# A change to a kernel

A Trainium2 kernel in raw Bass. Each change is traced through the code before it is run; then its result is given, and at the end why.

## The inputs

From the reference program:

~~~python
D_MODEL = 1024
BATCH = 1
SEQ = 256
DEPTH = 2
CONV_DIM = 512
CONV_WIDTH = 3
RET_HEADS = 4
RET_HEAD_DIM = 128
RET_DIM = RET_HEADS * RET_HEAD_DIM
GLA_HEADS = 4
GLA_KEY_HEAD_DIM = 64
GLA_VAL_HEAD_DIM = 128
GLA_KEY_DIM = GLA_HEADS * GLA_KEY_HEAD_DIM
GLA_VAL_DIM = GLA_HEADS * GLA_VAL_HEAD_DIM
GLA_GATE_RANK = 16
GLA_GATE_TAU = 16.0
N_BRANCHES = 3
CHUNK = 64
D_FF = (((8 * D_MODEL + 2) // 3 + 255) // 256) * 256
ROPE_BASE = 10000.0
EPS = 1e-6
IN_COLS = 3 * CONV_DIM + 4 * RET_DIM + 2 * GLA_KEY_DIM + 2 * GLA_VAL_DIM + GLA_GATE_RANK + N_BRANCHES * D_MODEL
GRID_W = 64
CTX_LEN = 256
CONV_K = 31
MLSTM_HEADS = 4
MLSTM_DIM = 1024
MLSTM_HEAD_DIM = MLSTM_DIM // MLSTM_HEADS
MLSTM_CHUNK = 64
M_INIT = -1e30
ATTN_HEADS = 8
ATTN_KV_HEADS = 2
ATTN_GROUP = ATTN_HEADS // ATTN_KV_HEADS
ATTN_HEAD_DIM = 64
ATTN_DIM = ATTN_HEADS * ATTN_HEAD_DIM
KV_DIM = ATTN_KV_HEADS * ATTN_HEAD_DIM
Q_BLOCK = 128
ROPE_THETA = 10000.0
D_FF_2 = 2816
FFN_CONV_K = 3
N_BRANCH = 3
def setup_inputs(seed=0):
    out = dict(first_inputs(seed))
    for name, value in second_inputs(seed + 1).items():
        if name != "x":
            out[name + "_2"] = value
    return out
def setup_inputs(seed=0):
    import zlib
    import numpy as np
    out = dict(_drawn_inputs(seed))
    spreads = {}
    factors = {'ada_b_2': 4.141,
     'norm1_w_2': 8.0,
     'norm2_w_2': 8.0,
     'branch_gate_b_2': 8.0,
     'conv_dw_b_2': 8.0,
     'conv_ln_w_2': 8.0,
     'conv_ln_b_2': 8.0,
     'mlstm_norm_w_2': 8.0,
     'q_norm_w_2': 8.0,
     'k_norm_w_2': 8.0,
     'ffn_conv_b_2': 8.0}
    for name, (base, spread) in spreads.items():
        noise = np.random.default_rng([zlib.crc32(name.encode()), seed]).standard_normal(out[name].shape)
        drawn = base * np.exp(spread * noise) if base else spread * noise
        out[name] = jnp.asarray(drawn.astype(out[name].dtype))
    for name, factor in factors.items():
        out[name] = (out[name] * factor).astype(out[name].dtype)
    return out
~~~

## The kernel

This version passes the check below. Parts that the changes do not touch are left out, as marked.

~~~python
import numpy as np
import concourse.bass as bass
from concourse import mybir
from concourse.alu_op_type import AluOpType as ALU
F32 = mybir.dt.float32
F32R = mybir.dt.float32r
I32 = mybir.dt.int32
ACT = mybir.ActivationFunctionType
AX_X = mybir.AxisListType.X
P = 128
D = 1024
KD = D // P
SEQ = 256
T2 = 2 * SEQ
X_PIECES = 4
CTX, LAT = (0, SEQ), (SEQ, T2)
DEPTH = 2
EPS = 1e-6
CONV = 512
RH, RD = 4, 128
GH, GK, GV = 4, 64, 128
GTAU = 16.0
RANK = 16
FF = 2816
NFF = FF // P
FF_HALF = NFF // 2
CONV_K = 31
PAD = CONV_K // 2
MH, MD = 4, 256
AH, AKV, AD = 8, 2, 64
AG = AH // AKV
GRID_W = 64
M_INIT = -1e30
GLA_LEVELS = [64, 32, 16, 8, 4, 2, 1]
N_LEV = len(GLA_LEVELS) + 2
UNIT = 8
RAW, SPLIT = 3, 4
MODS = 6
ADA_LAYER = MODS * KD
ADA_UNITS = DEPTH * ADA_LAYER
ADA_SLOTS = 6
ADA_COLS = D // 4
GATES = list(range(3 * KD))
POST1, MID1, PRE1 = 3 * KD, 3 * KD + 1, 3 * KD + 2
FFNS = list(range(3 * KD + 3, 3 * KD + 3 + NFF))
POST2, MID2, PRE2 = FFNS[-1] + 1, FFNS[-1] + 2, FFNS[-1] + 3
N_PLACES = PRE2 + 1
def spread(n, places):
    out = [0] * N_PLACES
    for i in range(n):
        out[places[i * len(places) // n]] += 1
    return out
def ada_places(l):
    counts = spread(18, GATES[2:])
    for place, n in ((POST1, 2), (MID1, 2), (PRE1, 2)):
        counts[place] += n
    for place, n in enumerate(spread(20 if l < DEPTH - 1 else 24, FFNS[:NFF - 4])):
        counts[place] += n
    if l < DEPTH - 1:
        counts[POST2] += 2
        counts[MID2] += 2
    assert sum(counts) == ADA_LAYER
    at, n = [], l * ADA_LAYER
    for more in counts:
        at.append(list(range(n, n + more)))
        n += more
    return at
ADA_AT = [ada_places(_l) for _l in range(DEPTH)]
ROWS_AT, TURN_AT, MOD_AT = {}, {}, {}
for _l in range(DEPTH):
    _free = 0
    for _place, _units in enumerate(ADA_AT[_l]):
        for _u in _units:
            if _u % KD == KD - 1 and _place < POST2:
                _next = [p for p in GATES + FFNS if p > _place and p >= _free]
                ROWS_AT[_l, _next[0]] = TURN_AT[_l, _next[1]] = MOD_AT[_l, _next[2]] = _u // KD
                _free = _next[2]
class Tile:
    def __init__(self, name, array, layer, rows, cols):
        self.name, self.array, self.layer, self.rows, self.cols = name, array, layer, rows, cols
        self.k = len(rows)
        self.wide = len(cols) // P
def span(start, n=P):
    return list(range(start, start + n))
def stream_tiles():
    full = list(range(KD))
    out = []
    def put(name, array, layer, cols, rows=None):
        out.append(Tile(name, array, layer, full if rows is None else rows, cols))
    cu, cb, cc, rq, rk, rv, rg, gq, gk, gv, gr, ga, gates = np.cumsum(
        [0, CONV, CONV, CONV, 512, 512, 512, 512, 256, 256, 512, 512, RANK]).tolist()
    for l in range(DEPTH):
        for i in range(2):
            put("gq", "w_in", l, span(gq + i * P))
            put("gk", "w_in", l, span(gk + i * P))
        put("ga", "w_in", l, span(ga, RANK) + [-1] * (P - RANK))
        for h in range(RH):
            put("rq", "w_in", l, span(rq + h * P))
            put("rk", "w_in", l, span(rk + h * P))
        for v in range(2):
            put("rv", "w_in", l, span(rv + 256 * v, 256))
        for v in range(2):
            put("gv", "w_in", l, span(gv + 256 * v, 256))
        for i in range(4):
            put("cu", "w_in", l, span(cu + i * P))
            put("cc", "w_in", l, span(cc + i * P))
# ... lines 107 to 109 left out
        for i in range(4):
            put("gr", "w_in", l, span(gr + i * P))
        for b, name in enumerate(("w_branch_a", "w_branch_b", "w_branch_c")):
            for f in range(KD):
                put("gate", "w_in", l, span(gates + b * D + f * P))
                put("branch", name, l, span(f * P), list(range(4)))
        for f in range(KD):
            put("out", "w_out", l, span(f * P))
        for t in range(NFF):
            put("ffg", "w_ffn_gate", l, span(t * P))
            put("ffu", "w_ffn_up", l, span(t * P))
        for f in range(KD):
            put("ffd", "w_ffn_down", l, span(f * P), list(range(NFF)))
    cu, mq, mk, mv, mo, mg, aq, ak, av, bg = np.cumsum([0, 2 * CONV, D, D, D, D, 16, 512, 128, 128]).tolist()
    pair = [span(j * AD, AD) + span((j + AG) * AD, AD) for j in range(AG)]
# ... lines 125 to 162 left out
def att_steps(l):
    return [(q, j, g, T2 if q >= 2 else SEQ) for q in range(0 if l < DEPTH - 1 else 2, 4)
            for j in range(AG) for g in range(AKV)]
def att_before(l):
    return sum(len(att_steps(i)) for i in range(l))
EARLY = 3
TAPS1 = [0, 6, 11, 16, 21, 26, CONV_K]
def mixer2(l):
    out = [("c", 0), ("c", 1), ("glu", 0), ("c", 2), ("c", 3), ("taps", (0, 0, CONV_K)), ("glu", 2),
           ("q", 0), ("q", 1), ("q", 2), ("q", 3), ("k", 0)]
    fill = [[("v", 0)], [("mg", 0)], [("vturn", 0), ("gturn", 0), ("gate", (0, 0))], [("mq", 0), ("glsg", 0)],
            [("mk", 0)], [("mv", 0)], [("gate", (0, f)) for f in range(1, EARLY)]]
    out.append(("qsq", 0))
    for j in range(AG + 3):
        if j <= AG:
            out.append(("qsum", j))
        if j < AG:
            out.append(("qsq", j + 1))
        if j >= 2:
            out.append(("qrot", j - 2))
        out += fill[j]
        if 1 <= j <= AG + 1:
            out.append(("qscale", j - 1))
        if j:
            out.append(("taps", (2, TAPS1[j - 1], TAPS1[j])))
    out.append(("gsum", 0))
    n = len(att_steps(l)) + 2
    ln_at = {0: 0, 1: 1, 4: 2, 6: 3}
    conv = []
    for f in range(KD + 1):
        if f < KD:
            conv += [("gate", (0, f))] if f >= EARLY + 2 else []
            conv.append(("branch", (0, f)))
        if f:
            conv.append(("merge", (0, f - 1)))
    placed = 0
    for i in range(n):
        out.append(("att", i))
        if i in ln_at:
            out.append(("ln", ln_at[i]))
            out += [("gate", (0, EARLY + ln_at[i]))] if ln_at[i] < 2 else []
        if i > 6:
# ... lines 205 to 207 left out
    def merges(*fs):
        return [(s, (1, f)) for f in fs for s in ("gate", "branch", "merge")]
    out += [("rows", 0)] + merges(0)
    for h in range(MH):
        out += [("mscore", h), ("mmax", (h, 0)), ("em", (h, 0)), ("warg", (h, 0, 0)), ("warg", (h, 0, 1)),
                ("wmul", (h, 0, 0)), ("warg", (h, 0, 2)), ("wmul", (h, 0, 1)), ("wmul", (h, 0, 2))]
        out.append(("mo", h))
        out += [("mv", h)] if h else []
        out += [("acc", (h, 0, 0)), ("warg", (h, 0, 3)), ("acc", (h, 0, 1)), ("wmul", (h, 0, 3)),
# ... lines 217 to 222 left out
        out += [("mq", h + 1)] if h + 1 < MH else [("gate", (2, 1))]
        out.append(("hsq", h))
        out += [("mk", h + 1)] if h + 1 < MH else []
        out.append(("hout", h))
    for f in range(KD):
        out += [("gate", (2, f + 1))] if 1 <= f < KD - 1 else []
        out += [("branch", (2, f)), ("merge", (2, f))]
    return out
TILES = stream_tiles()
N_BLOCKS = sum(t.k * t.wide for t in TILES)
N_UNITS = N_BLOCKS // UNIT
# ... lines 234 to 238 left out
    def put(block):
        nonlocal n
        blocks[n // UNIT, :, n % UNIT, :block.shape[1]] = block
        n += 1
# ... lines 243 to 259 left out
def vector_layout():
    at, out = 0, {}
    def put(name, n):
        nonlocal at
        out[name] = (at, n)
        at += n
# ... lines 266 to 273 left out
    for l in range(DEPTH):
# ... lines 275 to 284 left out
        put(("k_norm_w_2", l), 1)
        put(("ffn_conv_w_2", l), 3 * 2 * NFF)
        put(("ffn_conv_b_2", l), 2 * NFF)
        put(("ada_b_2", l), 6 * KD)
    put("c", 2 * KD)
    return out, at
VEC, N_VEC = vector_layout()
def pack_vectors(inputs):
    vec = np.zeros((P, N_VEC), np.float32)
    def columns(a):
        return np.ascontiguousarray(a.reshape(-1, P).T)
# ... lines 296 to 311 left out
CONST_PARTS = [("ones", P), ("ident", P), ("rot_ret", P), ("rot_att", P), ("upto", P), ("from", P),
               ("one64", P), ("cos_ax", SEQ), ("sin_ax", SEQ), ("head_row", MH * P), ("inv_freq", 1)]
CONST = {}
for _name, _n in CONST_PARTS:
    CONST[_name] = (sum(n for _, n in CONST_PARTS[:len(CONST)]), _n)
N_CONST = sum(n for _, n in CONST_PARTS)
N_DECAY = RH * 3 * P
def constants():
    c = np.zeros((P, N_CONST), np.float32)
    def at(name):
        return c[:, CONST[name][0]:CONST[name][0] + CONST[name][1]]
    p, n = np.arange(P)[:, None], np.arange(P)[None, :]
    at("ident")[:] = p == n
    def rotation(half):
        r = np.zeros((P, P), np.float32)
        for base in range(0, P, 2 * half):
            for i in range(half):
                r[base + half + i, base + i] = -1.0
                r[base + i, base + half + i] = 1.0
        return r
# ... lines 332 to 342 left out
    at("cos_ax")[:] = np.tile(np.cos(ang).T, (4, 1))
    at("sin_ax")[:] = np.tile(np.sin(ang).T, (4, 1))
# ... lines 345 to 347 left out
    at("inv_freq")[:, 0] = np.tile((10000.0 ** (-np.arange(half, dtype=np.float32) / half)).astype(np.float32), 2)
    decay = np.zeros((P, RH, 3, P), np.float32)
    for h in range(RH):
        log_g = np.log(1.0 - 2.0 ** (-5.0 - h))
        for b, off in enumerate((0, P, 0)):
            diff = n + off - p
            decay[:, h, b, :] = np.where(diff >= 0, np.exp(log_g * np.maximum(diff, 0)), 0.0)
    masks = np.zeros((P, len(GLA_LEVELS) + 1, P), np.int32)
    for i, m in enumerate(GLA_LEVELS):
        masks[:, i, :] = (p // (2 * m) == n // (2 * m)) & (p % (2 * m) < m) & (n % (2 * m) >= m)
    masks[:, -1, :] = p == n
    return c, decay.reshape(P, N_DECAY), masks.reshape(P, -1)
class Expect:
    def __init__(self, engine):
        self.engine, self.seen = engine, {}
    def need(self, sem, more=1):
        self.seen[sem.name] = self.seen.get(sem.name, 0) + more
        self.engine.wait_ge(sem, self.seen[sem.name])
    def later(self, sem, more):
        self.seen[sem.name] = self.seen.get(sem.name, 0) + more
        return self.seen[sem.name]
class Chain:
    def __init__(self, engine, sem):
        self.engine, self.sem, self.n = engine, sem, 0
    def do(self, instruction):
        instruction.then_inc(self.sem, 1)
        self.n += 1
        return self.n
    def settle(self, n=None):
        self.engine.wait_ge(self.sem, self.n if n is None else n)
FEW, MANY = [0, 1], [0, 1, 3, 4, 5, 6, 7]
class Place:
    def __init__(self):
        self.first_out, self.first_block, self.outs = [], [], []
        self.bank, self.before, last_out = [], [], {}
        out = block = 0
        for t in TILES:
            self.first_out.append(out)
            self.first_block.append(block)
            n = 1
            if t.wide == 2:
                n = 2 if t.array == "w_in" else T2 // P
            self.outs.append(n)
            pool = MANY if t.name in ("fa", "fg", "fd") or t.array == "w_out_2" else FEW
            for i in range(out, out + n):
                at = pool[(pool.index(self.bank[-1]) + 1) % len(pool)] if i and self.bank[-1] in pool else pool[0]
                self.bank.append(at)
                self.before.append(last_out.get(at, 0))
                last_out[at] = i + 1
            out += n
            block += t.k * t.wide
        self.free, ends = [None] * N_UNITS, 0
        for i, t in enumerate(TILES):
            b0, b1 = self.first_block[i], self.first_block[i] + t.k * t.wide
            for u in range(b0 // UNIT, (b1 - 1) // UNIT + 1):
# ... lines 403 to 409 left out
PLACE = Place()
FFN2_AT = [next(i for i, t in enumerate(TILES) if t.name == "fa" and t.layer == l) for l in range(DEPTH)]
def load_order():
    tile_of = {}
    for i, t in enumerate(TILES):
        if t.array == "w_in" or t.array in ("w_branch_a", "w_branch_b", "w_branch_c", "w_out") or t.name in ("ffu", "ffd"):
            tile_of.setdefault((t.layer, t.name), []).append(i)
    def unit_after(i):
        return (PLACE.first_block[i] + TILES[i].k * TILES[i].wide - 1) // UNIT - 1
    order = [(n - RAW - SPLIT, 0, n) for n in range(N_UNITS)]
    for l in range(DEPTH):
        def at(place):
            if place in GATES:
                return unit_after(tile_of[l, "branch"][place])
            if place < FFNS[0]:
                return unit_after(tile_of[l, "out"][KD - 1])
            if place in FFNS:
                return unit_after(tile_of[l, "ffu"][place - FFNS[0]])
            return unit_after(tile_of[l, "ffd"][KD - 1])
# ... lines 429 to 433 left out
LOADS = load_order()
def mixer_stack_kernel(nc, stream, vectors, consts, decay, gla_masks, positions, x_in, ctx_in, out):
    names = set()
    class Region:
        def __init__(self, start, size):
            self.at, self.end = start, start + size
        def put(self, name, shape, dtype=F32):
            size = 4 * int(np.prod(shape[1:]))
            size += -size % 32
            assert self.at + size <= self.end, (name, self.at + size - self.end)
            assert name not in names
            names.add(name)
            t = nc.alloc_sbuf_tensor_at(name, shape, dtype, offset=self.at)
            self.at += size
            return t
        def view(self):
            return Region(self.at, self.end - self.at)
        def part(self, size):
            self.at += size
            assert self.at <= self.end
            return Region(self.at - size, size)
# ... lines 455 to 473 left out
    RY = sbuf.part(8 * NFF * SEQ)
    RE = sbuf.view()
# ... lines 476 to 574 left out
    def c_(name):
        return cst[:, CONST[name][0]:CONST[name][0] + CONST[name][1]]
    def v_(name, l, i=0, n=1):
        return vec[:, VEC[name, l][0] + i:VEC[name, l][0] + i + n]
    ident, ones = c_("ident"), c_("ones")
    def query_squares(j):
        return pt_sb[:, 0, :] if j % 2 else a_sq[:, :]
    def query_roots(j):
        return p_sb[:, 0, :] if j % 2 else sd[:, :]
    def gate_rows(b, f):
        return wgt[:, f, :] if b == 0 and f < EARLY else gate_sb[:, f % 2, :]
    banks = [nc.alloc_psum_tensor(f"bank{i}", [P, T2], F32) for i in range(8)]
    STAT, X = banks[2], banks[3:8]
    def sem(name):
        return nc.alloc_semaphore(name)
# ... lines 590 to 598 left out
    tile_done = sem("tile_done")
    tile_out = sem("tile_out")
# ... lines 601 to 659 left out
    def spans(direction, tile, c0):
        own = tile * P
        if direction == 0:
            lo = max(own, c0)
            return [(lo, T2)], own if own >= c0 else None
        if tile < 2:
            if c0:
                return [(SEQ, T2)], None
            return ([(0, T2)] if tile == 1 else [(0, P), (SEQ, T2)]), own
        return [(SEQ, own + P)], own
    ORDER = {0: [0, 1, 2, 3], 1: [1, 0, 3, 2]}
    def hull(ranges):
        return ranges[0][0], ranges[-1][1]
    with nc.Block() as block:
# ... lines 674 to 681 left out
            def load(unit):
                if unit >= RAW:
                    sp.wait_ge(lo_ready, unit - RAW + 1)
                sp.dma_start(raw[:, unit % RAW, :], stream[ADA_UNITS + unit]).then_inc(raw_loaded[unit % RAW], 16)
            def load_modulation(unit):
                l, i, slot = unit // ADA_LAYER, unit % ADA_LAYER, unit % ADA_SLOTS
                if i >= ADA_SLOTS:
                    sp.wait_ge(ada_used, unit - ADA_SLOTS + 1)
                else:
                    sp.wait_ge(y_rows, 2 * RH * l + (RH if slot < ADA_SLOTS - 1 else 2 * RH))
                    sp.wait_ge(gla_o_out, GH * (l + 1))
                sp.dma_start(ada_raw[slot], stream[unit].rearrange("p (a n) -> p a n", n=SEQ))\
                    .then_inc(ada_loaded[slot], 16)
# ... lines 695 to 711 left out
        def _(pool):
            step = RAW * SPLIT
            def low_part(unit, ordinal):
                pool.wait_ge(hi_ready, ordinal)
                nc.gpsimd.tensor_tensor(w_lo[:, unit % SPLIT, :], raw[:, unit % RAW, :], w_hi[:, unit % SPLIT, :],
                                        ALU.subtract).then_inc(lo_ready, 1)
            with pool.Fori(0, N_UNITS // step) as i:
                for j in range(step):
                    low_part(j, i * step + (j + 1))
            for unit in range(N_UNITS // step * step, N_UNITS):
                low_part(unit, unit + 1)
        @block.tensor
        def _(pe):
            E = Expect(pe)
            at = {"tile": 0, "unit": -1, "stat": 0, "rows": 0}
            def wait_unit(u):
                if u > at["unit"]:
                    pe.wait_ge(lo_ready, u + 1)
                    at["unit"] = u
            def bank_of(n):
                if PLACE.before[n]:
                    pe.wait_ge(tile_out, PLACE.before[n])
                return banks[PLACE.bank[n]]
            def product(x_hi, x_lo, c0, c1, count=1, fresh=None, late=None, more=1):
                for i_tile in range(count):
                    t, n, b = TILES[at["tile"]], PLACE.first_out[at["tile"]], PLACE.first_block[at["tile"]]
                    acc = bank_of(n)[:, c0:c1]
                    for k in range(t.k):
# ... lines 740 to 749 left out
                        if k == t.k - 1:
                            last.then_inc(tile_done, 1)
                        elif i == UNIT - 1:
                            last.then_inc(unit_used, 1)
                    at["tile"] += 1
            def values(first, count=1):
                for _ in range(count):
                    t, n, b = TILES[at["tile"]], PLACE.first_out[at["tile"]], PLACE.first_block[at["tile"]]
                    for i in range(PLACE.outs[at["tile"]]):
                        acc = bank_of(n + i)[:, 0:2 * P]
                        c = first + i * P
                        for k in range(t.k):
# ... lines 762 to 766 left out
                            last = nc.tensor.matmul(acc, h_lo[:, k, c:c + P], wh, start=False, stop=k == t.k - 1)
                        last.then_inc(tile_done, 1)
                    at["tile"] += 1
            def row_sum(i, n, row, c0, c1, weights=ones):
                E.need(sq_ready)
                if i == 0:
                    if at["stat"]:
                        E.need(std_ready)
                    at["stat"] += 1
                last = nc.tensor.matmul(STAT[:, c0:c1], weights, row, start=i == 0, stop=i == n - 1)
                if i == n - 1:
                    last.then_inc(stat_ready, 1)
            def last_rows_sum(c0, c1):
                row_sum(0, 2, work[:, 0, c0:c1], c0, c1)
                E.need(sq_tile, KD)
                nc.tensor.matmul(STAT[:, c0:c1], ones, work[:, KD - 1, c0:c1], start=False, stop=True)\
                    .then_inc(stat_ready, 1)
            def norm_sum(k, c0, c1):
                row_sum(k, KD, work[:, k, c0:c1], c0, c1)
            def norm_sums(c0, c1):
                for k in range(KD):
                    norm_sum(k, c0, c1)
            def projected(x_hi, x_lo, c0, c1, cols, fresh, more=1):
                product(x_hi, x_lo, c0, c1, KD, fresh=fresh, more=more)
                last_rows_sum(*cols)
            def modulation_unit(unit):
                part, k, slot = unit // KD, unit % KD, unit % ADA_SLOTS
                acc = X[1 + part % 3]
                pe.wait_ge(ada_loaded[slot], 16 * (unit // ADA_SLOTS + 1))
                if unit == 0:
                    pe.wait_ge(silu_c_ready, 1)
                if k == 0 and part >= 3:
                    pe.wait_ge(ada_rows_out, part - 2)
                for j in range(4):
                    last = nc.tensor.matmul(acc[32 * j:32 * j + 2, 0:ADA_COLS], silu_c[:, k, :], ada_raw[slot][:, j, :],
                                            start=k == 0, stop=k == KD - 1)
                last.then_inc(ada_used, 1)
            def turn_modulation(part):
                pe.wait_ge(ada_rows_out, part + 1)
                pe.wait_ge(gla_o_out, GH * (part // MODS + 1))
                if part:
                    pe.wait_ge(mod_ready, part)
                for j in range(2):
                    last = nc.tensor.transpose(X[4][:, j * P:(j + 1) * P], ada_rows[:, j * P:(j + 1) * P], ident)
                last.then_inc(ada_turned, 1)
            def modulation_at(l, place):
                for unit in ADA_AT[l][place]:
                    modulation_unit(unit)
                if (l, place) in TURN_AT:
                    turn_modulation(TURN_AT[l, place])
            pe.wait_ge(ones_loaded, 16)
            c0, c1 = LAT
            for l in range(DEPTH):
                norm_sums(c0, c1)
                if l:
                    modulation_at(l - 1, PRE2)
                pe.wait_ge(cst_loaded, 16)
                outs = {}
# ... lines 825 to 911 left out
                product(y1_hi, y1_lo, 0, SEQ, KD, fresh=merged_ready)
                modulation_at(l, POST1)
                last_rows_sum(c0, c1)
                modulation_at(l, MID1)
                norm_sums(c0, c1)
                modulation_at(l, PRE1)
                for t in range(NFF):
                    product(h_hi, h_lo, c0, c1, 2, fresh=None if t else h_ready)
                    modulation_at(l, FFNS[t])
                product(hid_hi, hid_lo, 0, SEQ, KD, fresh=ff_ready)
                modulation_at(l, POST2)
                last_rows_sum(c0, c1)
                modulation_at(l, MID2)
            for l in range(DEPTH):
                c0 = 0 if l < DEPTH - 1 else SEQ
# ... lines 927 to 931 left out
                for step, i in mixer2(l):
# ... lines 933 to 969 left out
                    elif step == "gsum":
                        E.need(lsg_ready)
                        for t in range(4):
                            for d in range(2):
# ... lines 974 to 977 left out
                                else:
                                    parts = [(j, "ones") for j in (0, 1, *range(t + 1, 4))] + [(t, "from")]
                                for n, (j, name) in enumerate(parts):
                                    last = nc.tensor.matmul(X[4][:, (2 * t + d) * MH:(2 * t + d + 1) * MH], c_(name),
                                                            lsg[:, j, 8 * d + MH:8 * d + 2 * MH], start=n == 0,
# ... lines 983 to 1088 left out
        def _(act):
            E = Expect(act)
            C = Chain(act, act_chain)
            at = {"tile": 0, "unit": 0}
            def split_through(u):
                while at["unit"] <= min(u, N_UNITS - 1):
                    n = at["unit"]
                    act.wait_ge(raw_loaded[n % RAW], 16 * (n // RAW + 1))
                    if n >= SPLIT:
                        kind, count = PLACE.free[n - SPLIT]
                        act.wait_ge(tile_done if kind == "tile" else unit_used, count)
                    nc.scalar.activation(w_hi[:, n % SPLIT, :], raw[:, n % RAW, :], ACT.Copy).then_inc(hi_ready, 1)
                    at["unit"] += 1
            def next_tile():
                i = at["tile"]
                first, t = PLACE.first_block[i], TILES[i]
                last = (first + t.k * t.wide - 1) // UNIT
                split_through(first // UNIT + SPLIT - 1 if t.wide == 2 else last + SPLIT - 1)
                at["tile"] += 1
                return PLACE.first_out[i]
            def take(dst, c0, c1, func=ACT.Copy, scale=1.0, bias=0.0):
                n = next_tile()
                E.need(tile_done)
                src = banks[PLACE.bank[n]][:dst.shape[0], c0:c1]
                if len(dst.shape) == 3:
                    src = src.rearrange("p (s n) -> p s n", n=SEQ)
                nc.scalar.activation(dst, src, func, bias=bias, scale=scale).then_inc(tile_out, 1)
            def take_values(dst, v):
                n = next_tile()
                for i in range(PLACE.outs[at["tile"] - 1]):
                    E.need(tile_done)
                    nc.scalar.activation(dst[:, i, v * 2 * P:(v + 1) * 2 * P], banks[PLACE.bank[n + i]][:, 0:2 * P],
                                         ACT.Copy).then_inc(tile_out, 1)
            def square(k, src, c0, c1, done):
                nc.scalar.activation(work[:, k, c0:c1], src[:, k, c0:c1], ACT.Square).then_inc(done, 1)
            def squares_of_x(c0, c1, updated=True):
                for k in range(KD):
                    if updated:
                        E.need(x_ready)
                    else:
                        act.wait_ge(x_loaded[k * X_PIECES // KD], 16)
                    square(k, xs, c0, c1, sq_ready)
            def root(c0, c1, n, dst=sd):
                nc.scalar.preload_act_table(ACT.Sqrt)
                E.need(stat_ready)
                nc.scalar.activation(dst[:, c0:c1], STAT[:, c0:c1], ACT.Sqrt, bias=eps[:, 0:1], scale=1.0 / n)\
                    .then_inc(std_ready, 1)
            def split_norm(c0, c1):
                for k in range(KD):
                    E.need(norm_rows)
                    nc.scalar.activation(h_hi[:, k, c0:c1], work[:, k, c0:c1], ACT.Copy).then_inc(hi_done, 1)
            def split_shifted(n, l, c0):
                for k in range(KD):
                    E.need(norm_rows)
                    for i in range(c0 // SEQ, 2):
                        part = slice(i * SEQ, (i + 1) * SEQ)
                        last = nc.scalar.activation(h_hi[:, k, part], work[:, k, part], ACT.Identity,
                                                    bias=mod[:, l, 3 * n * KD + k, i:i + 1])
                    last.then_inc(hi_done, 1)
            def take_rows(x0, x1):
                c0, c1 = LAT
                for f in range(KD):
                    n = next_tile()
                    E.need(tile_done)
                    src = banks[PLACE.bank[n]][:, x0:x1]
                    nc.scalar.activation(work[:, f, c0:c1], src, ACT.Square).then_inc(sq_tile, 1)
                    nc.scalar.activation(mix[:, f, c0:c1], src, ACT.Copy).then_inc(tile_out, 1)
            def square_update(c0, c1, next_norm):
                for f in range(KD + 1):
                    if next_norm and f:
                        act.wait_ge(tile_out, n + 1)
                        square(f - 1, xs, c0, c1, sq_tile)
                    if f < KD:
                        n = next_tile()
                        E.later(tile_done, 1)
            E.need(eps_ready)
            c0, c1 = LAT
            for l in range(DEPTH):
                squares_of_x(c0, c1, updated=l > 0)
                root(c0, c1, D)
                split_through(0)
                split_norm(c0, c1)
                def split_y(b, rows):
                    E.need(y_rows)
                    nc.scalar.activation(y1_hi[:, b, :], rows, ACT.Copy).then_inc(y_hi_done, 1)
                def square_heads(o, i):
                    nc.scalar.activation(o_sq[:, i, :], o[:, 2 * i:2 * i + 2, :], ACT.Square).then_inc(sq_ready, 1)
                for step, i in MIX1:
                    if step == "g":
                        for j in range(2):
                            take(gqk[:, 0, j, :], c0, c1, scale=GK ** -0.5)
                            take(gqk[:, 1, j, :], c0, c1)
                        take(ga_t[:, :], c0, c1)
                    elif step == "r":
                        take(rq_raw[:, i, 0, :], c0, c1, scale=RD ** -0.5)
                        take(rq_raw[:, i, 1, :], c0, c1)
                    elif step == "rv":
                        take_values(rv, i)
                    elif step == "gv":
                        take_values(gv, i)
                    elif step == "c":
                        if i >= 2:
                            act.wait_ge(conv_used, 4 * l + i - 1)
                        for j in range(3):
                            take(conv_in[:, i % 2, j, :], c0, c1)
                    elif step == "rg":
                        for j in range(RH):
                            take(silu_r[:, j, :], c0, c1, ACT.Silu)
                    elif step == "gr":
                        for j in range(GH):
                            take(silu_g[:, j, :], c0, c1, ACT.Silu)
                    elif step == "logit":
                        act.wait_ge(vec_loaded, 16)
                        E.need(logit_done)
                        for j in range(2):
                            last = nc.scalar.activation(logit[:, j, :], X[0][:, j * SEQ:(j + 1) * SEQ], ACT.Identity,
                                                        bias=v_("gla_b_a", l, j))
                        last.then_inc(logit_out, 1)
                        act.wait_ge(logit_out, l + 1)
                        C.do(nc.scalar.activation(gdec[:, :, :], logit[:, :, :], ACT.Abs))
                        C.settle()
# ... lines 1210 to 1239 left out
                def merged(f):
                    E.need(merged_rows)
                    nc.scalar.activation(y1_hi[:, f, :], mix[:, f, c0:c1], ACT.Copy).then_inc(merged_hi, 1)
                for b in range(3):
                    for f in range(KD):
                        if b or f >= 2:
                            act.wait_ge(merge_used, 3 * KD * l + KD * b + f - 1)
                        take(gate1[:, f % 2, :], c0, c1, ACT.Tanh, scale=0.5)
                        take(branch1[:, f % 2, :], 0, SEQ, scale=0.5)
# ... lines 1249 to 1266 left out
                split_norm(c0, c1)
                for t in range(NFF):
                    take(ff_g[:, t % 2, :], c0, c1, ACT.Silu)
                    take(ff_u[:, t % 2, :], c0, c1)
# ... lines 1271 to 1273 left out
                E.need(ff_rows)
                nc.scalar.activation(hid_hi[:, NFF - 1, :], ff_p[:, (NFF - 1) % 2, :], ACT.Copy).then_inc(ff_hi, 1)
                take_rows(0, SEQ)
                root(c0, c1, D)
            act.wait_ge(mod_ready, MODS * DEPTH)
            act.wait_ge(ctx_loaded, 16)
            act.wait_ge(half_ready, 1)
            for l in range(DEPTH):
                c0 = 0 if l < DEPTH - 1 else SEQ
# ... lines 1283 to 1289 left out
                for step, i in mixer2(l):
                    if step == "c":
                        if i >= 2:
                            act.wait_ge(cin_used, 4 * l + i - 1)
                        take(cin[:, i % 2, 0, cols], c0, T2, scale=0.5)
                        take(cin[:, i % 2, 1, cols], c0, T2, ACT.Tanh, scale=0.5)
# ... lines 1296 to 1314 left out
                    elif step == "gate":
                        b, f = i
                        n = KD * (3 * l + b) + f
                        if b or f >= EARLY + 2:
                            act.wait_ge(merge2_used, n - 1)
                        i_bias = (0, 2, 1)[b] * KD + f
                        take(gate_rows(b, f)[:, cols], c0, T2, ACT.Tanh, scale=0.5, bias=half_b[:, l, i_bias:i_bias + 1])
                    elif step == "branch":
                        b, f = i
                        n = KD * (3 * l + b) + f
                        if n >= 2:
                            act.wait_ge(merge2_used, n - 1)
                        take(branch_sb[:, f % 2, cols], c0, T2, scale=0.5)
                    elif step == "qsq":
                        a = c0 if i < AG else 0
                        act.wait_ge(tile_out, outs["q", i] if i < AG else outs["k", 0])
                        nc.scalar.activation(query_squares(i)[:, a:T2], aq[:, i, a:T2], ACT.Square).then_inc(sq_ready, 1)
                    elif step == "qsum":
                        if i >= 2:
                            act.wait_ge(aq_scaled, (AG + 1) * l + i - 1)
                        root(c0 if i < AG else 0, T2, AD, query_roots(i))
                    elif step == "vturn":
# ... lines 1337 to 1346 left out
                    elif step == "att":
# ... lines 1348 to 1353 left out
                        if 1 <= i <= len(steps):
                            keys, b = steps[i - 1][3], (i - 1) % 2
                            E.need(a_turned)
                            if i > 2:
                                act.wait_ge(a_o_done, before + i - 2)
                            nc.scalar.activation(pt_sb[:, b, 0:keys], X[2 + b][:, 0:keys], ACT.Copy).then_inc(a_pt, 1)
                        if i >= 2 and steps[i - 2][2] == 1:
                            q, j, _, _ = steps[i - 2]
                            act.wait_ge(a_o_done, before + i - 1)
                            nc.scalar.activation(y2_hi[:, 4 + j, q * P:(q + 1) * P], X[4][:, 0:P], ACT.Copy)\
                                .then_inc(a_o_hi, 1)
# ... lines 1365 to 1369 left out
                    elif (step, i) == ("ln", 1):
                        act.wait_ge(aq_scaled, (AG + 1) * (l + 1))
                        root(c0, T2, CONV)
                    elif (step, i) == ("ln", 2):
# ... lines 1374 to 1385 left out
                    elif step == "em":
                        h, d = i
                        E.need(em_in)
                        if d:
                            act.wait_ge(m_taken, 2 * (l * MH + h) + 1)
                        nc.scalar.activation(em[:, cols], X[4][:, cols], ACT.Exp, scale=-1.0).then_inc(em_out, 1)
                    elif step == "warg":
# ... lines 1393 to 1402 left out
                    elif step == "hout":
                        for j in range(2):
                            E.need(y_rows)
                            nc.scalar.activation(y2_hi[:, 2 * i + j, cols], hacc[:, j, cols], ACT.Copy)\
                                .then_inc(y_hi_done, 1)
                    outs[step, i] = E.seen.get(tile_done.name, 0)
                act.wait_ge(tile_done, outs["gate", (2, KD - 1)])
                for f in range(KD):
                    E.need(merged_rows)
# ... lines 1412 to 1415 left out
                for half in range(2):
                    n0 = NFF * l + FF_HALF * half
                    gate_bank = []
                    for t in range(FF_HALF + 2):
                        if t < FF_HALF:
                            if t >= 2:
                                act.wait_ge(ff2_rows, n0 + t - 1)
                            for j in range(2):
                                n, i = next_tile(), j * NFF + half * FF_HALF + t
                                E.need(tile_done)
                                nc.scalar.activation(fc[:, t % 2, j, cols], banks[PLACE.bank[n]][:, c0:T2], ACT.Identity,
                                                     bias=v_("ffn_conv_b_2", l, i),
                                                     scale=v_("ffn_conv_w_2", l, 2 * NFF + i)).then_inc(fc_mid, 1)
                            gate_bank.append(banks[PLACE.bank[n]])
                        if 1 <= t <= FF_HALF:
                            E.need(fc_rows)
# ... lines 1432 to 1439 left out
        def _(dve):
            E = Expect(dve)
            C = Chain(dve, dve_chain)
            V = nc.vector
            MUL, ADD, SUB = ALU.mult, ALU.add, ALU.subtract
            def inverse_root(c0, c1, roots=sd):
                E.need(std_ready)
                C.do(V.reciprocal(roots[:, c0:c1], roots[:, c0:c1]))
                C.settle()
            def norm1(name, l):
                c0, c1 = LAT
                inverse_root(c0, c1)
                for k in range(KD + 2):
                    if k < KD:
                        V.scalar_tensor_tensor(work[:, k, c0:c1], xs[:, k, c0:c1], v_(name, l, k), sd[:, c0:c1],
                                               MUL, MUL).then_inc(norm_rows, 1)
                    if k >= 2:
                        E.need(hi_done)
                        V.tensor_tensor(h_lo[:, k - 2, c0:c1], work[:, k - 2, c0:c1], h_hi[:, k - 2, c0:c1], SUB)\
                            .then_inc(h_ready, 1)
            def add_square(k, c0, c1):
                E.need(sq_tile)
                if k > 1:
                    C.settle(added[0])
                if k:
                    last = V.tensor_tensor(work[:, 0, c0:c1], work[:, 0, c0:c1], work[:, k, c0:c1], ADD)
                    if k < KD - 2:
                        added[0] = C.do(last)
                    else:
                        last.then_inc(sq_ready, 1)
            added = {}
            def add_normed(name, l):
                c0, c1 = LAT
                E.later(tile_out, KD)
                for k in range(KD - 1):
                    add_square(k, c0, c1)
                E.later(sq_tile, 1)
                inverse_root(c0, c1)
                dve.wait_ge(tile_out, E.seen[tile_out.name])
                written = []
                for k in range(KD + 1):
                    if k < KD:
                        written.append(C.do(V.scalar_tensor_tensor(work[:, k, c0:c1], mix[:, k, c0:c1], v_(name, l, k),
                                                                   sd[:, c0:c1], MUL, MUL)))
                    if k:
# ... lines 1485 to 1488 left out
            def rotation_angles():
# ... lines 1490 to 1493 left out
                ROUND = 1.5 * 2.0 ** 23
                TURN = (6.28125, 0.0019350051879882812)
# ... lines 1496 to 1513 left out
            def take_modulation(part):
                dve.wait_ge(ada_used, KD * (part + 1))
                V.tensor_copy(ada_rows, X[1 + part % 3][:, 0:ADA_COLS]).then_inc(ada_rows_out, 1)
            def add_modulation(part):
                l, i = part // MODS, part % MODS * KD
                dve.wait_ge(ada_turned, part + 1)
                turned = X[4][:, 0:2 * P].rearrange("p (c j r) -> p j c r", c=2, j=4)[:, :, :, 0:2]
                bias = v_("ada_b_2", l, i, KD).rearrange("p (j c) -> p j c", c=2).unsqueeze(3).to_broadcast([P, 4, 2, 2])
                V.tensor_tensor(mod[:, l, i:i + KD, :].rearrange("p (j c) s -> p j c s", c=2), turned, bias, ADD)\
                    .then_inc(mod_ready, 1)
            def modulation_at(l, place):
                if (l, place) in MOD_AT:
                    add_modulation(MOD_AT[l, place])
                if (l, place) in ROWS_AT:
                    take_modulation(ROWS_AT[l, place])
            for i in range(X_PIECES):
                dve.wait_ge(x_loaded[i], 16)
            dve.wait_ge(vec_loaded, 16)
            c0, c1 = LAT
            for l in range(DEPTH):
# ... lines 1534 to 1538 left out
                def pairs(level):
                    return gmask[:, level, :].unsqueeze(1).unsqueeze(1).to_broadcast([P, 2, 2, P])
                def blocks_of(bank):
                    return bank[:, :].rearrange("p (h j n) -> p h j n", h=2, j=2)
                def head_norm(o, i, name):
                    inverse_root(0, T2)
                    for h in (2 * i, 2 * i + 1):
                        C.do(V.scalar_tensor_tensor(o[:, h, :], o[:, h, :], v_(name, l, h),
                                                    sd[:, h % 2 * SEQ:(h % 2 + 1) * SEQ], MUL, MUL))
                    C.settle()
                    for h in (2 * i, 2 * i + 1):
                        gate = (silu_r if o is o_ret else silu_g)[:, h, :]
                        V.tensor_tensor(o[:, h, :], o[:, h, :], gate, MUL).then_inc(y_rows, 1)
                def head_low(o, i, first):
                    for h in (2 * i, 2 * i + 1):
                        E.need(y_hi_done)
                        last = V.tensor_tensor(y1_lo[:, first + h, :], o[:, h, :], y1_hi[:, first + h, :], SUB)
                    if i:
                        last.then_inc(y_ready, 1)
# ... lines 1558 to 1662 left out
                def merged_low(f):
                    E.need(merged_hi)
                    V.tensor_tensor(y1_lo[:, f, :], mix[:, f, SEQ:T2], y1_hi[:, f, :], SUB).then_inc(merged_ready, 1)
# ... lines 1666 to 1694 left out
                for t in range(NFF):
                    E.need(tile_out, 2)
                    if t >= 2:
                        dve.wait_ge(ff_ready, NFF * l + t - 1)
                    V.tensor_tensor(ff_p[:, t % 2, :], ff_g[:, t % 2, :], ff_u[:, t % 2, :], MUL).then_inc(ff_rows, 1)
                    if t:
                        dve.wait_ge(ff_hi, NFF * l + t)
                        V.tensor_tensor(hid_lo[:, t - 1, :], ff_p[:, (t - 1) % 2, :], hid_hi[:, t - 1, :], SUB)\
                            .then_inc(ff_ready, 1)
                    modulation_at(l, FFNS[t])
                dve.wait_ge(ff_hi, NFF * (l + 1))
                V.tensor_tensor(hid_lo[:, NFF - 1, :], ff_p[:, (NFF - 1) % 2, :], hid_hi[:, NFF - 1, :], SUB)\
                    .then_inc(ff_ready, 1)
# ... lines 1708 to 1725 left out
            def add_gated(part_of_mod, l, c0, first_tile, next_norm):
                for f in range(KD):
                    n = PLACE.first_out[first_tile + f]
                    E.later(tile_out, 1)
                    dve.wait_ge(tile_done, n + 1)
                    for i in range(c0 // SEQ, 2):
                        part = slice(i * SEQ, (i + 1) * SEQ)
# ... lines 1733 to 1751 left out
            for l in range(DEPTH):
# ... lines 1753 to 1764 left out
                def by_stream(rows):
                    return rows.rearrange("p (s n) -> p s n", n=SEQ)
                steps, before = att_steps(l), att_before(l)
                outs = {}
                COUNT = {"c": 2, "q": 1, "k": 1, "v": 1, "mg": 1, "mq": 2, "mk": 2, "mv": 4, "mo": 2, "gate": 1, "branch": 1}
# ... lines 1770 to 2000 left out
def kernel(**inputs):
# ... lines 2002 to 2005 left out
    def rows(a):
        return np.ascontiguousarray(a.T.reshape(KD, P, SEQ).transpose(1, 0, 2))
# ... lines 2008 to 2018 left out
    args = [nc.dram_tensor(n, a.shape, mybir.dt.from_np(a.dtype), kind="ExternalInput").ap()
            for n, a in arrays.items()]
    out = nc.dram_tensor("out_rows", (P, KD, SEQ), F32, kind="ExternalOutput").ap()
# ... lines 2022 to 2025 left out
~~~

## The check

Each version is built for the chip and then run in the instruction-level simulator with its race detector on. The run must end, and the outputs must be finite and agree with the reference within bounds. A version can fail by a data race, a semaphore race, a deadlock, NaN or inf, wrong values, a read of memory that it has not written, or a refusal by the build. The simulator fills memory that was never written with NaN and refuses most reads of bytes that still belong to an earlier tile. The race detector takes semaphore waits and drains, with what follows from them, as order. Queue order serves between TensorE's matmuls and transposes, except in the row-tile case below; on another engine it does not order a compute instruction's write after an earlier compute instruction's read, whatever the distance. It also counts as data races, when nothing orders them, two engines on one PSUM bank and 32-partition quadrant, reads included; two matmuls from different row tiles of one tiling mode into one bank and quadrant; and two Pool instructions in which different Q7 cores both read or both write the same 16 partitions, the cores being counted from each operand's start partition. A wait on an engine's compute instruction covers its earlier compute instructions. Most reads of SBUF or PSUM bytes last written under another tensor's name are refused, padding included.

## Change 1, to the kernel above

~~~diff
--- before.py
+++ after.py
@@ -51,14 +51,15 @@
         out[places[i * len(places) // n]] += 1
     return out
 def ada_places(l):
-    counts = spread(18, GATES[2:])
-    for place, n in ((POST1, 2), (MID1, 2), (PRE1, 2)):
+    counts = spread(14 if l < DEPTH - 1 else 17, GATES[2:])
+    for place, n in ((POST1, 2), (MID1, 4), (PRE1, 5)):
         counts[place] += n
-    for place, n in enumerate(spread(20 if l < DEPTH - 1 else 24, FFNS[:NFF - 4])):
+    for place, n in enumerate(spread(15 if l < DEPTH - 1 else 20, FFNS[:NFF - 4])):
         counts[place] += n
     if l < DEPTH - 1:
         counts[POST2] += 2
-        counts[MID2] += 2
+        counts[MID2] += 4
+        counts[PRE2] += 2
     assert sum(counts) == ADA_LAYER
     at, n = [], l * ADA_LAYER
     for more in counts:
@@ -1154,13 +1155,14 @@
                     nc.scalar.activation(work[:, f, c0:c1], src, ACT.Square).then_inc(sq_tile, 1)
                     nc.scalar.activation(mix[:, f, c0:c1], src, ACT.Copy).then_inc(tile_out, 1)
             def square_update(c0, c1, next_norm):
+                outs = []
                 for f in range(KD + 1):
+                    if f < KD:
+                        outs.append(next_tile())
+                        E.later(tile_done, 1)
                     if next_norm and f:
-                        act.wait_ge(tile_out, n + 1)
+                        act.wait_ge(tile_out, outs[f - 1] + 1)
                         square(f - 1, xs, c0, c1, sq_tile)
-                    if f < KD:
-                        n = next_tile()
-                        E.later(tile_done, 1)
             E.need(eps_ready)
             c0, c1 = LAT
             for l in range(DEPTH):
~~~

### Trace

1. Hunks.
- `ada_places`: moves modulation units among places. Layer 0 is now 14 gate, POST1 2, MID1 4, PRE1 5, FFN 15, POST2 2, MID2 4, PRE2 2. Layer 1 is 17, 2, 4, 5, 20. This feeds ADA_AT, ROWS_AT, TURN_AT, MOD_AT and LOADS; it touches ada_raw slots, banks 4 to 7, ada_rows, ada_used, ada_rows_out, ada_turned and mod_ready.
- `square_update`: `next_tile()` for tile f now precedes the square of f-1, with tile numbers kept in `outs`. It touches w_hi, hi_ready, work and sq_tile.

2. Sums: 14+2+4+5+15+2+4+2 = 48 and 17+2+4+5+20 = 48 = MODS*KD. The assert holds.

3. Layer 0 schedule. GATES are 0..23, POST1 24, MID1 25, PRE1 26, FFNS 27..48, POST2 49, MID2 50, PRE2 51. Gate units use i*22//14 + 2, so unit 7 is at 13 and unit 13 at 22. Units 14,15 are at 24, 16-19 at 25, 20-24 at 26. FFN units 25..39 use i*18//15 + 27: unit 31 at 34, unit 39 at 43. Units 40,41 are at 49, 42-45 at 50, 46,47 at 51. Rows/turn/mod places: part 0 14/15/16, part 1 27/28/29, part 2 29/30/31, part 3 35/36/37, part 4 44/45/46. Part 5 is excluded by `_place < POST2`, as it was when unit 47 stood in MID2.

4. Layer 1. Unit 55 (i=7) is at 11, unit 63 (i=15) at 330//17+2 = 21, units 65,66 at 24, 67-70 at 25, 71-75 at 26, and 76..95 in the FFN: unit 79 at 29, unit 87 at 36, unit 95 at 44. Parts: 6 at 12/13/14, 7 at 22/23/27, 8 at 27/28/29, 9 at 30/31/32, 10 at 37/38/39, 11 at 45/46/47. All fit below 49, so no `_next[2]` is missing.

5. Part 7 is the odd one: turned at 23 but added at 27. Can bank 7 be overwritten between? Places 24 to 26 hold `product(y1_hi, ...)`, whose tiles use FEW = banks 0 and 1, the sums in bank 2, and modulation in banks 4 to 6. Nothing printed there writes X[4]. The turn of part 8 at 28 waits `mod_ready` >= 8, which is the add of part 7.

6. ada_rows at place 27 on VectorE: `modulation_at` runs the add first, which waits `ada_turned` >= 8, then `take_modulation(8)` overwrites ada_rows. The PE read is over. Layer 0 place 29 (add 1, take 2) has the same shape with `ada_turned` >= 2.

7. Accumulator reuse, `ada_rows_out >= part - 2` at k == 0. Part 3 starts with unit 24 at 26 and needs part 0 (14). Part 4, unit 32, FFN index 8, place 35, needs part 1 (27). Part 5, unit 40 at 49, needs part 2 (29). Part 6, unit 48 at layer 1 place 2, needs part 3. Part 9, unit 72 at 26, needs part 6 (12). Part 10, unit 80 at 30, needs part 7 (22). Part 11, unit 88 at 37, needs part 8 (27). In each case the take precedes the PE wait in VectorE's program, so no cycle arises, and the wait also keeps VectorE's bank read apart from PE writes.

8. New use of PRE2: PE runs units 46,47 in layer 1 after `norm_sums`, through `if l: modulation_at(l - 1, PRE2)`. Part 5 uses X[3] = bank 6, started at unit 40; between MID2 and PRE2 PE issues only the STAT sums, so the open group and its has_written bits stay intact.

9. Slots of 46,47 are 4 and 5. Their next loads are units 52,53 with i = 4,5, which wait for y_rows rather than ada_used. Is the slot still being read? The wait asks y_rows >= 8+4 and 8+8, values reached only in layer 1. `head_norm` increments it after `std_ready`, fed by stat_ready from a PE matmul issued after unit 47; matmuls complete in program order. Covered.

10. The slots share space with mixer buffers, as the y_rows and gla_o_out waits suggest. Early layer 1 writers printed are work, h_hi, h_lo and sd, of which work and h are already used beside the modulation units. The ACT takes need `tile_done` of tiles behind PRE2 on PE. VectorE's lines 1534 to 1538 are left out.

11. Where VectorE takes part 5 is also left out. If it stood before the x update of layer 0's end, `ada_used >= 48` would now close a cycle: x_ready, squares, norm_sums, PRE2. Taken after that update, even before `inverse_root`, it only waits on PE work behind norm_sums, and norm_sums does not need it. The printed lines do not show the bad placement; PE and `load_order`'s `at` already provide for PRE2.

12. SP order. Main load n has key n-7; a place after a tile ending in unit U has key U-1, so loads to U+6 are before its modulation loads. PE reaches POST1, MID1 and PRE1 with lo_ready to U, and ACT's last out tile splits to U+3, both below U+6. A modulation load waiting on units used at 24 to 26 therefore does not hold back a main load those places need. PRE2 keys at the last ffd tile similarly; unit 47 waits ada_used >= 42, met at POST2. The exact keys (429 to 433) are left out.

13. `square_update`. Trip f=0: next_tile for tile 0, no square. f=1: next_tile(1), then wait `outs[0] + 1`, square 0. f=7: next_tile(7), square 6. f=8: no tile, square 7. The wait values equal the old `n + 1`; E.later is called eight times, as before.

14. Could next_tile(f) wait on something that needs square f-1? It splits up to unit last_f+3, waiting for the freeing of last_f-1. That unit belongs to tile f or earlier, and its weights are already split. PE needs a bank: MANY has seven, so tile 7 needs tile 0's `tile_out`, which VectorE can give once tile 0 is done, before any square. Tile 1's update is not needed for it. If VectorE then waits for sq_tile inside `add_gated` (partly left out), PE still finishes tile f and ACT proceeds. No cycle is seen.

15. Are the moved Copies safe? Each w_hi write keeps its wait on the freed slot, and lo_ready preceded the PE use. Square f-1 still waits for xs's update, and no order between Copy and Square is relied on. With next_norm false only an empty ninth trip remains.

16. Weighing: no printed line fails. The riskiest new access is PE reading slots 4 and 5 and writing bank 6 in layer 1; the y_rows wait closes the slot reuse, and PE order before the next tiles closes the printed mixer writers. The residue is the unseen place of part 5's take. The forecast is a pass.

Verdict before the run: it passes the check (chance of passing: 82 in 100).

### Result

The version passed the check. It also gave the right result on a Trainium2 chip.

## Why change 1 passed

A near version deadlocked:

~~~text
DeadlockException: Deadlock detected!
simulate(): machine quiescent with 9 timeline(s) still parked — deadlock:
  Core 0: PE waits for DVE, DVE waits for PE.
  The program has branches, so an instruction said to be still to come may never run.
  Core 0: PE is stuck at I-6272 (EventSemaphore, just before kernel.py:811): ada_rows_out (Sem110) is 5 and must be >= 6. DVE I-26468 (TensorCopy, kernel.py:1518) would add 1, but comes 176 instructions after I-26178, where DVE is stuck; 5 more instructions would add to it.
[cut]
~~~

From that version to this one:

~~~diff
--- before.py
+++ after.py
@@ -55,10 +55,10 @@
     for place, n in ((POST1, 2), (MID1, 4), (PRE1, 5)):
         counts[place] += n
-    for place, n in enumerate(spread(13 if l < DEPTH - 1 else 20, FFNS[:NFF - 4])):
+    for place, n in enumerate(spread(15 if l < DEPTH - 1 else 20, FFNS[:NFF - 4])):
         counts[place] += n
     if l < DEPTH - 1:
         counts[POST2] += 2
         counts[MID2] += 4
-        counts[PRE2] += 4
+        counts[PRE2] += 2
     assert sum(counts) == ADA_LAYER
     at, n = [], l * ADA_LAYER
~~~

The easiest break is the `_place < POST2` filter. Only a part whose last unit stands before POST2 gets entries in `ROWS_AT`, `TURN_AT` and `MOD_AT`. In layer 0 the FFN places now hold units 25 to 39, so unit 39, the last of part 4, falls at place 27 + 14*18//15 = 43. Part 4 is taken, turned and added at 44, 45 and 46. Part 5 ends at unit 47 in PRE2 and is outside the filter, as it was in MID2; its take and turn are in left-out lines.

The near version spread 13 units over the FFN places, so they ended at unit 37. Unit 39 fell at POST2 and part 4 dropped out of all three tables. The sum was still 48, so the assert held. The takes then numbered parts 0 to 3 plus, likely, the unprinted one of part 5: five. `turn_modulation(5)` waits `pe.wait_ge(ada_rows_out, part + 1)`, that is 6. This fits "ada_rows_out (Sem110) is 5 and must be >= 6". VectorE's next take, likely part 6, with five more after it for 7 to 11, comes behind the point where VectorE waits for PE, likely on `ada_turned`. The rule comes from the code, the cycle from the message.

The trace in hindsight. Step 3 decided it: it places unit 39 at 43, gives part 4 at 44/45/46 and notes the filter, though the last step names other accesses as riskiest. In step 7, "FFN index 8" holds as the index of the place, since `FFNS[8]` is 35. Among the FFN units, unit 32 has index 32 - 25 = 7, and 27 + 7*18//15 = 35 as well. That step's list omits part 7 (unit 56, place 12, `ada_rows_out` >= 5) and part 8 (unit 64, place 22, >= 6). Steps 10, 11, 12 and 14 rested partly on left-out lines. The passing run settles for the simulator, and the correct chip run for that run, that part 5's take and turn, the load keys and `add_gated` form no cycle.

To carry over. When work units are redistributed among places, check for each part where its last unit lands against the filter that creates its take and turn, since a count that still sums correctly does not show a part that was dropped.
